# A change to a kernel

A Trainium2 kernel in Tile for eight cores. Each change is traced through the code before it is run; then its result is given, and at the end why.

## The inputs

From the reference program:

~~~python
D_MODEL = 1024
BATCH = 1
SEQ = 512
DEPTH = 1
NSA_HEADS = 16
NSA_KV_GROUPS = 2
NSA_HEADS_PER_GROUP = NSA_HEADS // NSA_KV_GROUPS
NSA_HEAD_DIM = 64
CMP_BLOCK = 32
CMP_STRIDE = 16
CMP_HIDDEN = 256
SLC_BLOCK = 64
SLC_TOPN = 16
WINDOW = 512
Q_BLOCK = 128
ROPE_THETA = 500000.0
ROPE_DIM = NSA_HEAD_DIM // 4
FORCED_SCORE = 1.0e4
RET_HEADS = 8
RET_KEY_DIM = 64
RET_VAL_DIM = 128
RET_CHUNK = 128
RET_ROPE_THETA = 10000.0
D_FF = 2816
EPS = 1e-6
GN_EPS = 1e-5
NEG_INF = -1e30
NSA_Q_W = NSA_HEADS * NSA_HEAD_DIM
NSA_KV_W = NSA_KV_GROUPS * NSA_HEAD_DIM
NSA_GATE_W = 3 * NSA_HEADS
RET_QK_W = RET_HEADS * RET_KEY_DIM
RET_V_W = RET_HEADS * RET_VAL_DIM
IN_WIDTHS = (NSA_Q_W, NSA_KV_W, NSA_KV_W, NSA_KV_W, NSA_KV_W, NSA_KV_W, NSA_KV_W,
             NSA_GATE_W, RET_QK_W, RET_QK_W, RET_V_W, RET_V_W, 2 * D_MODEL)
D_IN = sum(IN_WIDTHS)
kernel_name = "hybrid_nsa_retention_macaron"
_drawn_inputs = setup_float32
def setup_float32(seed: int = 0) -> dict:
    key = jax.random.key(0)
    ks = jax.random.split(key, 24)
    f32 = jnp.float32
    def w(k, shape, fan_in):
        return jax.random.normal(k, shape, f32) * (fan_in ** -0.5)
    def gain(k, shape):
        return 1.0 + 0.02 * jax.random.normal(k, shape, f32)
    L = DEPTH
    return {
        "x": jax.random.normal(ks[0], (BATCH, SEQ, D_MODEL), f32),
        "ffn1_norm": gain(ks[1], (L, D_MODEL)),
        "ffn1_w_gate": w(ks[2], (L, D_MODEL, D_FF), D_MODEL),
        "ffn1_w_up": w(ks[3], (L, D_MODEL, D_FF), D_MODEL),
        "ffn1_w_down": w(ks[4], (L, D_FF, D_MODEL), D_FF),
        "mix_norm": gain(ks[5], (L, D_MODEL)),
        "w_in": w(ks[6], (L, D_MODEL, D_IN), D_MODEL),
        "cmp_pos_emb": 0.1 * jax.random.normal(ks[7], (L, CMP_BLOCK, NSA_HEAD_DIM), f32),
        "cmp_k_w1": w(ks[8], (L, CMP_BLOCK * NSA_HEAD_DIM, CMP_HIDDEN), CMP_BLOCK * NSA_HEAD_DIM),
        "cmp_k_w2": w(ks[9], (L, CMP_HIDDEN, NSA_HEAD_DIM), CMP_HIDDEN),
        "cmp_v_w1": w(ks[10], (L, CMP_BLOCK * NSA_HEAD_DIM, CMP_HIDDEN), CMP_BLOCK * NSA_HEAD_DIM),
        "cmp_v_w2": w(ks[11], (L, CMP_HIDDEN, NSA_HEAD_DIM), CMP_HIDDEN),
        "ret_gn_gain": gain(ks[12], (L, RET_HEADS, RET_VAL_DIM)),
        "w_branch_nsa": w(ks[13], (L, NSA_Q_W, D_MODEL), NSA_Q_W),
        "w_branch_ret": w(ks[14], (L, RET_V_W, D_MODEL), RET_V_W),
        "w_out": w(ks[15], (L, D_MODEL, D_MODEL), D_MODEL),
        "ffn2_norm": gain(ks[16], (L, D_MODEL)),
        "ffn2_w_gate": w(ks[17], (L, D_MODEL, D_FF), D_MODEL),
        "ffn2_w_up": w(ks[18], (L, D_MODEL, D_FF), D_MODEL),
        "ffn2_w_down": w(ks[19], (L, D_FF, D_MODEL), D_FF),
        "final_norm": gain(ks[20], (D_MODEL,)),
    }
def setup_float32(seed=0):
    import zlib
    import numpy as np
    out = dict(_drawn_inputs(seed))
    spreads = {}
    factors = {'ffn1_norm': 5.488,
     'mix_norm': 4.097,
     'cmp_pos_emb': 46.688,
     'ret_gn_gain': 23.187,
     'ffn2_norm': 20.517,
     'final_norm': 25.781}
    for name, (base, spread) in spreads.items():
        noise = np.random.default_rng([zlib.crc32(name.encode()), seed]).standard_normal(out[name].shape)
        drawn = base * np.exp(spread * noise) if base else spread * noise
        out[name] = __import__('jax').numpy.asarray(drawn.astype(out[name].dtype))
    for name, factor in factors.items():
        out[name] = (out[name] * factor).astype(out[name].dtype)
    return out
def setup_inputs():
    return {k: jnp.asarray(v).astype(jnp.bfloat16) for k, v in setup_float32(0).items()}
~~~

## The kernel

This version passes the check below. Parts that the changes do not touch are left out, as marked.

~~~python
import numpy as np
import ml_dtypes
import concourse.bass as bass
import concourse.tile as tile
from concourse import mybir
from concourse.kernels.custom_comms.mesh import (
    tile_mesh_allgather_device,
    tile_mesh_alltoall_device,
    tile_mesh_einops_device,
)
GROUPS = [list(range(8))]
BF = mybir.dt.bfloat16
F32 = mybir.dt.float32
ACT = mybir.ActivationFunctionType
ALU = mybir.AluOpType
AX = mybir.AxisListType
S = 512
D = 1024
T = 256
NCH = 2
TOK = T // 8
FF = 352
EPS = 1e-6
GN_EPS = 1e-5
NEG = -1.0e30
CSLOT = (0, 32)
CN0 = (0, 15)
CNB = (15, 16)
MT = ((0, 128), (128, 128), (256, 96))
ALL = ("core_a", "core_b", "hbm")
def input_shard_spec():
    return {
        "ffn1_w_gate": (None, None, ALL),
        "ffn1_w_up": (None, None, ALL),
        "ffn1_w_down": (None, ALL, None),
        "w_branch_nsa": (None, None, ALL),
        "w_branch_ret": (None, None, ALL),
        "ffn2_w_gate": (None, None, ALL),
        "ffn2_w_up": (None, None, ALL),
        "ffn2_w_down": (None, ALL, None),
    }
P0 = ("eye", "et", "sel")
P1 = ("neg", "negT", "cau", "ncT", "ncq")
def _bf(a):
    return np.ascontiguousarray(np.asarray(a, dtype=np.float32)).astype(ml_dtypes.bfloat16)
def _tables():
# ... lines 47 to 55 left out
    for a in range(128):
        for b in range(128):
            bm[a, b] = 1.0 if a % 32 == b % 32 else 0.0
    t["bm"] = bm
    q = np.arange(128)[:, None]
# ... lines 61 to 65 left out
    for ch in range(2):
# ... lines 67 to 95 left out
    for ch in range(2):
# ... lines 97 to 106 left out
    for h in range(8):
        lg = np.log(1.0 - 2.0 ** (-5.0 - h))
        gq = np.exp((tok - 255.5) * lg)[:, None] * 64 ** -0.5
        gk = np.exp(-(tok - 255.5) * lg)[:, None]
        for i, g in enumerate((gq, gk)):
            rt[h, :, 0, i] = np.concatenate([c, c], 1) * g
# ... lines 113 to 119 left out
def kernel(tc, ins, outs):
# ... lines 121 to 124 left out
    grp = pid // 4
    from contextlib import ExitStack
    with ExitStack() as st:
        cst = st.enter_context(tc.sbuf_pool(name="cst", bufs=1))
        wk = st.enter_context(tc.sbuf_pool(name="wk", bufs=2))
        ps1 = st.enter_context(tc.psum_pool(name="ps1", bufs=8))
        def sb(shape, dt, name, tag=None):
            return cst.tile(shape, dt, name=name, tag=tag or name)
        ONE = {"ropeA8", "ropeB8", "ropeA32", "ropeB32", "junk", "junk2", "m1", "ow", "on", "a_", "h0", "x3", "G", "G0"}
        def wt(shape, dt, tag, bufs=None):
            bufs = 3 if tag == "yh" else bufs
            kw = {"bufs": bufs or (1 if tag in ONE else 2)}
            return wk.tile(shape, dt, name=tag, tag=tag, **kw)
        def bank(shape, dt=F32):
            return ps1.tile(shape, dt, name="s", tag="s")
        POOL = mybir.EngineType.Pool
        lastp = [None]
        def pooled(fn, *a, **k):
            if lastp[0] is None:
                r = fn(*a, **k)
            else:
                with tc.issue_after(lastp[0]):
                    r = fn(*a, **k)
            lastp[0] = next(i for i in reversed(nc.cur_bb.bb.instructions)
                            if i.engine == POOL and "RemoteWait" not in type(i).__name__)
            return r
        def bload(out, in_, *_):
            return nc.sync.dma_start(out=out, in_=in_)
        x0 = wt([128, 4, D], BF, "big")
        xv = ins["x"][0].rearrange("(t p) d -> p t d", p=128)
        for t in range(2):
            nc.sync.dma_start(out=x0[:, t, :], in_=xv[:, t, :])
        xs = sb([128, NCH, 256], BF, "xs")
        p0 = sb([128, 320], BF, "p0")
        g8 = sb([8, 128], BF, "g8")
        nc.scalar.dma_start(out=g8[:], in_=ins["ffn1_norm"][0].rearrange("(k p) -> k p", p=128))
        gT = sb([128, 8], F32, "gT")
        nc.scalar.dma_start(out=p0[:], in_=dr["p0"][:])
        eye = p0[:, 0:128]
        et = p0[:, 128:192].rearrange("p (a b) -> p a b", a=2)
        sel = p0[0:4, 192:320]
        wg1 = sb([128, 8, FF], BF, "wg1")
        wu1 = sb([128, 8, FF], BF, "wu1")
        wd1 = sb([128, 3, D], BF, "wd1")
        gu2 = []
        wd2 = sb([128, 3, D], BF, "wd2")
        def load_gu(n, wg, wu, lag):
            for t_, src in ((wg, ins[n + "_w_gate"]), (wu, ins[n + "_w_up"])):
                for h in range(2):
                    v = src[0].rearrange("(k p) c -> p k c", p=128)
                    bload(t_[:, 4 * h:4 * h + 4, :], v[:, 4 * h:4 * h + 4, :], lag)
        def load_d(n, wd, lag):
            first = bload(wd[:, 0:2, :], ins[n + "_w_down"][0, 0:256, :].rearrange("(m p) c -> p m c", p=128), lag)
            bload(wd[0:96, 2, :], ins[n + "_w_down"][0, 256:352, :], lag)
            return first
        load_gu("ffn1", wg1, wu1, 0)
        for t in range(2, 4):
            nc.sync.dma_start(out=x0[:, t, :], in_=xv[:, t, :])
        load_d("ffn1", wd1, 0)
        graw = sb([4, 4, 256], BF, "graw")
        posr = sb([32, 2, 64], BF, "posr")
        ca = sb([16, 2, 2, 16], F32, "ca")
        bm = sb([128, 128], F32, "bm")
        WT = sb([128, 8, 518], BF, "WT")
        WK = sb([128, 8, 768], BF, "WK")
        wv = ins["w_in"][0].rearrange("(k p) c -> p k c", p=128)
        def wsec(dst, cols, c0, n, s, stride, off):
            for i in range(s):
                bload(dst[:, :, cols + i * n:cols + (i + 1) * n],
                      wv[:, :, bass.ds(off + (c0 + i * stride), n)], 6)
        WF = sb([128, 8, 256], BF, "WF")
        for h in range(2):
# ... lines 197 to 214 left out
        pidp = nc.gpsimd.partition_id()
        def small_loads():
            for i, n in enumerate(("ffn1_norm", "mix_norm", "ffn2_norm", "final_norm")):
                src = ins[n][0] if n != "final_norm" else ins[n][:]
                pooled(nc.gpsimd.dma_start, out=graw[:, i, :], in_=src.rearrange("(j c) -> j c", j=4))
            pooled(nc.gpsimd.dma_start, out=bm[:], in_=dr["bm"][:])
        def small_loads2():
            for j in range(4):
                pooled(nc.gpsimd.dma_start, out=xs[32 * j:32 * j + 32, :, :],
                       in_=ins["x"][0].rearrange("(h t) c -> t h c", h=2)[bass.ds(pidp * TOK, TOK), :, 256 * j:256 * j + 256])
            for i in range(2):
                pooled(nc.gpsimd.dma_start, out=posr[:, i, :], in_=ins["cmp_pos_emb"][0])
            pooled(nc.gpsimd.dma_start, out=ca[:], in_=dr["ca"][:])
        gate = [None]
        def gated(d):
            tc.add_manual_dep(d.ins, gate[0].ins.name,
                              mybir.DependencyInfo(mybir.DependencyClass.Sync, mybir.DependencyReason.DATA), reason="pace")
        def loads1():
            gated(bload(nab[:], dr["nab"][:].rearrange("p (a t c) -> p a t c", a=2, t=4)))
            bload(kab[:], dr["kab"][bass.ds(pid, 1), :, :].rearrange("o p (c a d) -> p (o c) a d", c=2, a=2))
            wsec(WT, 256, 2864, 128, 2, 1024, pid * 128)
            wsec(WT, 512, 1792, 6, 1, 0, pid * 6)
            bload(rt[:], dr["rt"][bass.ds(pid, 1), :, :].rearrange("o p (a b c d) -> p (o a) b c d", a=4, b=2, c=2))
            bload(rgain[:], ins["ret_gn_gain"][0, bass.ds(pid, 1), :].broadcast_to([128, 128]))
            cw(0, 0, 8)
        def cw(i, l, n):
            v = ins[f"cmp_{'kv'[i]}_w1"][0].rearrange("(l d) c -> d l c", d=64)
            return bload(cw1[64 * i:64 * i + 64, l:l + n], v[:, l:l + n])
        def wf(i):
            return bload(WF[:, :, 128 * i:128 * i + 128], wv[:, :, bass.ds(4912 + 1024 * i + pid * 128, 128)])
        def loads1b():
            gated(cw(0, 8, 8))
            cw(0, 16, 16)
        def loads2():
            gated(cw(1, 0, 16))
            cw(1, 16, 16)
            for i, n in enumerate("kv"):
                bload(cw2[:, i], ins[f"cmp_{n}_w2"][0].rearrange("(a p) c -> p a c", p=128))
            bload(p1[:], dr["p1"][:])
            for i in range(2):
                bload(kaug[i][64:67, :], dr["oh"][:, i + 1, :])
            bload(kaugc[64:67, :], dr["oh"][:, 0, 0:128])
            wf(0)
        def loads3():
            gated(wf(1))
        def loads4():
            gated(bload(wbn[:], ins["w_branch_nsa"][0].rearrange("(k p) c -> p k c", p=128)))
            bload(wbr[:], ins["w_branch_ret"][0].rearrange("(k p) c -> p k c", p=128))
            for h in range(2):
                bload(wo[:, 2 * h:2 * h + 2, :], wov[:, 2 * h:2 * h + 2, :])
        def loads5():
            gated(bload(wo[:, 4:6, :], wov[:, 4:6, :]))
            bload(wo[:, 6:8, :], wov[:, 6:8, :])
        def ffn2_gu(i):
            w = sb([128, 8, FF], BF, ("wg2", "wu2")[i], tag=("wg1", "wu1")[i])
            gu2.append(w)
            v = ins["ffn2_w_" + ("gate", "up")[i]][0].rearrange("(k p) c -> p k c", p=128)
            gated(bload(w[:, 0:4, :], v[:, 0:4, :]))
            bload(w[:, 4:8, :], v[:, 4:8, :])
        def loads7():
            ffn2_gu(1)
            load_d("ffn2", wd2, 0)
        qaug = [sb([67, S], BF, f"qaug{h}") for h in range(2)]
        kaug = [sb([67, S], BF, f"kaug{b}") for b in range(2)]
        kaugc = sb([67, 128], BF, "kaugc")
        vaug = sb([128, 4, 2, 65], BF, "vaug")
        vaugc = sb([128, 65], BF, "vaugc")
        qr = sb([128, S], BF, "qrT")
        kr = sb([128, S], BF, "krT")
        vr = sb([128, 4, 128], BF, "vr")
        KV = [sb([128, S], BF, f"KV{h}") for h in range(2)]
        pos2 = sb([128, 32], BF, "pos2")
        gsp = sb([128, 4, 256], F32, "gsp")
        x1 = sb([128, NCH, 256], F32, "x1")
        x2 = sb([128, NCH, 256], F32, "x2")
        mhalf = sb([128, 1], F32, "mhalf")
        nc.gpsimd.memset(mhalf[:], -0.5)
        epst = sb([128, 1], F32, "epst")
        nc.gpsimd.memset(epst[:], D * EPS)
        d_ = wt([128, 1], F32, "dm")
# ... lines 295 to 297 left out
        def warm(n):
            p_ = bank([128, 512])
            for _ in range(n):
                nc.tensor.matmul(p_[:], wz[:, 0:128], wz[:], start=True, stop=True)
        def rsqrt_eps(out, v, eps):
            e_ = wt([128, 1], F32, "rse", 4)
            nc.vector.tensor_scalar(e_[:], v, eps, None, ALU.add)
            pooled(nc.gpsimd.tensor_tensor, out, e_[:], mhalf[:], ALU.pow)
        def ffn(hk, wg, wu, wd, ch, halves=False, tail=False):
            aT = wt([128, 3, T], BF, "a2")
            r_ = lambda v, o_: v.rearrange(o_ + " -> p r t s", r=8, t=2)
            pg = []
            if halves:
                for m in range(3):
                    pg.append(bank([128, 2, T]))
                for t in range(2):
                    for m, (o, n) in enumerate(MT):
                        for k in range(8):
                            nc.tensor.matmul(pg[m][0:n, 0, 128 * t:128 * t + 128], wg[:, k, o:o + n], hk(k)[:, 128 * t:128 * t + 128],
                                             start=k == 0, stop=k == 7)
                    yield f"h{t}"
            for m, (o, n) in enumerate(MT):
                if m == 2 and not halves:
                    continue
                p_ = pg[m] if halves else bank([128, 2, T])
                for i, w in enumerate((wg, wu)):
                    if i == 0 and halves:
                        continue
                    for k in range(8):
                        nc.tensor.matmul(p_[0:n, i, :], w[:, k, o:o + n], hk(k), start=k == 0, stop=k == 7)
                    if i == 0:
                        yield f"h{m}"
                sl = wt([128, T], BF, "sl")
                nc.scalar.activation(sl[0:n, :], p_[0:n, 0, :], ACT.Silu)
                gate[0] = nc.vector.tensor_tensor(r_(aT[0:n, m, :], "p (t r s)"), r_(sl[0:n, :], "p (r t s)"),
                                        r_(p_[0:n, 1, :], "p (r t s)"), ALU.mult)
                yield f"m{m}"
            if not halves:
                p_ = bank([128, 2, T])
                for k in range(8):
                    for w, o, n, at in ((wg, 256, 64, 0), (wg, 320, 32, 64), (wu, 320, 32, 96)):
                        nc.tensor.matmul(p_[at:at + n, 0, :], w[:, k, o:o + n], hk(k), start=k == 0, stop=k == 7)
                yield "h2"
                for k in range(8):
                    for t in range(2):
                        nc.tensor.matmul(p_[64 * t:64 * t + 64, 1, 0:128], wu[:, k, 256:320], hk(k)[:, 128 * t:128 * t + 128],
                                         start=k == 0, stop=k == 7)
                sl = wt([128, T], BF, "sl")
                sl2 = wt([128, T], BF, "sl2")
                for t in range(2):
                    nc.scalar.activation(sl[64 * t:64 * t + 64, 0:128], p_[0:64, 0, 128 * t:128 * t + 128], ACT.Silu)
                nc.scalar.activation(sl2[96:128, :], p_[64:96, 0, :], ACT.Silu)
                for t in range(2):
                    rows = slice(64 * t, 64 * t + 64)
                    nc.vector.tensor_tensor(r_(aT[0:64, 2, :], "p (t r s)")[:, 4 * t:4 * t + 4],
                                            sl[rows, 0:128].rearrange("p (r t s) -> p r t s", r=4, t=2),
                                            p_[rows, 1, 0:128].rearrange("p (r t s) -> p r t s", r=4, t=2), ALU.mult)
                gate[0] = nc.vector.tensor_tensor(r_(aT[64:96, 2, :], "p (t r s)"), r_(sl2[96:128, :], "p (r t s)"),
                                                  r_(p_[96:128, 0, :], "p (r t s)"), ALU.mult)
                yield "m2"
            if tail:
                sqrt_table()
            y = wt([128, 2, D], BF, "yh")
            z = wt([128, 2, D], BF, "z")
            for t in range(2):
                if tail and t:
                    cols = ((0, 512), (512, 256), (768, 256))
                    steps = [(n, m) for n in range(3) for m in range(3)]
                else:
                    cols = ((0, 512), (512, 512))
                    steps = [(n, m) for ms in ((0, 1), (2,)) for n in range(2) for m in ms]
                pn = [bank([128, 512]) for _ in cols]
                for n, m in steps:
                    kk = MT[m][1]
                    o, w = cols[n]
                    nc.tensor.matmul(pn[n][:, 0:w], aT[0:kk, m, 128 * t:128 * t + 128], wd[0:kk, m, o:o + w],
                                     start=m == 0, stop=m == 2)
                for n, (o, w) in enumerate(cols):
                    if n + 1 < len(cols):
                        nc.scalar.copy(y[:, t, o:o + w], pn[n][:, 0:w])
                    else:
                        gate[0] = nc.vector.tensor_copy(y[:, t, o:o + w], pn[n][:, 0:w])
                if tail:
                    pooled(tile_mesh_alltoall_device, tc, z[:, t, :], y[:, t, :],
                           "R (S p) f -> S (R p) f", replica_groups=GROUPS, stream=f"c{ch}_6{t}")
                if t == 0:
                    yield "d0"
            if not tail:
                pooled(tile_mesh_alltoall_device, tc, z[:].rearrange("p t f -> p (t f)"), y[:].rearrange("p t f -> p (t f)"),
                       "R (S p) f -> S (R p) f", replica_groups=GROUPS, stream=f"c{ch}_1")
            yield "d1"
            return z
        def sqrt_table():
            d_ = wt([128, 1], F32, "dm")
            nc.scalar.activation(d_[:], epst[:], ACT.Sqrt)
        def dsum(z, res, out):
            p_ = bank([128, 256])
            for t in range(2):
                for j in range(4):
                    nc.tensor.matmul(p_[32 * j:32 * j + 32, :], et[:, t, :], z[:, t, 256 * j:256 * j + 256],
                                     start=t == 0, stop=t == 1)
            nc.vector.scalar_tensor_tensor(out, p_[:], 0.5, res, ALU.mult, ALU.add)
        def sumsq(xin):
            junk = wt([128, 256], BF, "junk2")
            ss = wt([128, 1], F32, "ss2")
            nc.vector.scalar_tensor_tensor(junk[:], xin, 1.0, xin, ALU.mult, ALU.mult, accum_out=ss[:])
            return ss
        def rstd(ss):
            p_ = bank([128, 1])
            nc.tensor.matmul(p_[:], bm[:], ss[:], start=True, stop=True)
            rs = wt([128, 1], F32, "rs2")
            rsqrt_eps(rs[:], p_[:], D * EPS)
            return rs
        def norm_gather(xin, gi, ch, lab):
            ss = sumsq(xin)
            yield lab + "1"
            rs = rstd(ss)
            h = wt([128, 256], BF, "h2")
            nc.vector.scalar_tensor_tensor(h[:], xin, rs[:], gsp[:, gi, :], ALU.mult, ALU.mult)
            yield lab + "2"
            p_ = bank([128, 2, 4, TOK], BF)
            for c in range(2):
                nc.tensor.transpose(p_[:, c].rearrange("p j t -> p (j t)"), h[:, 128 * c:128 * c + 128], eye)
            hs = wt([128, 4, 2, TOK], BF, "hs")
            gate[0] = (nc.scalar.copy if lab == "e" else nc.vector.tensor_copy)(hs[:], p_[:].rearrange("p c j t -> p j c t"))
            hall = wt([128, 8, T], BF, "yh")
            pooled(tile_mesh_allgather_device, tc, hall[:].rearrange("p k (r t) -> p k r t", r=8),
                                       hs[:].rearrange("p j c t -> p (j c) t"), "R p k t -> S p k R t",
                                       replica_groups=GROUPS, stream=f"c{ch}_2")
            yield lab + "3"
            return hall, hs
        def rope(X, ta, tb, half, shp, pool, tag=""):
            A = wt(shp, F32, f"ropeA{half}{tag}")
            B = wt(shp, F32, f"ropeB{half}{tag}")
            def mul(*a):
                if pool:
                    return pooled(nc.gpsimd.tensor_tensor, *a)
                return nc.vector.tensor_tensor(*a)
            mul(A[:], X, ta, ALU.mult)
            mul(B[:][..., 0:half], X[..., half:2 * half], tb[..., 0:half], ALU.mult)
            mul(B[:][..., half:2 * half], X[..., 0:half], tb[..., half:2 * half], ALU.mult)
            mul(X, A[:], B[:], ALU.add)
        hT1 = wt([128, 8, S], BF, "big")
        def chain(ch):
            c0 = ch * T
            ti = 2 * ch
            es = []
            for t in (ti, ti + 1):
                junk = wt([128, D], BF, "junk")
                ss = wt([128, 1], F32, "ss")
                n = 512 if ch == 0 else D
                nc.scalar.activation(junk[:, 0:n], x0[:, t, 0:n], ACT.Square, scale=1.0 / 32, accum_out=ss[:])
                e_ = wt([128, 1], F32, "rse", 4)
                if ch == 0:
# ... lines 452 to 454 left out
                    nc.vector.scalar_tensor_tensor(e_[:], ss[:], EPS, sv[:], ALU.add, ALU.add)
                else:
                    nc.vector.tensor_scalar(e_[:], ss[:], EPS, None, ALU.add)
                rs = wt([128, 1], F32, "rs")
                pooled(nc.gpsimd.tensor_tensor, rs[:], e_[:], mhalf[:], ALU.pow)
                es.append(rs)
            yield "n0"
            hs_ = []
            for i, rs in enumerate(es):
                t = ti + i
                h = wt([128, D], BF, "h0", 2)
                if i and ch == 0:
                    nc.scalar.activation(h[:, 0:512], x0[:, t, 0:512], ACT.Copy, scale=rs[:])
                    nc.vector.tensor_scalar(h[:, 512:D], x0[:, t, 512:D], rs[:], None, ALU.mult)
                else:
                    nc.vector.tensor_scalar(h[:], x0[:, t, :], rs[:], None, ALU.mult)
                hs_.append(h)
            yield "n1"
            if ch == 0:
                p_ = bank([128, 8], BF)
                nc.tensor.transpose(p_[:], g8[:], eye[0:8, 0:8])
                nc.vector.tensor_copy(gT[:], p_[:])
            for i, h in enumerate(hs_):
                t = ti + i
                for a in range(2):
                    p_ = bank([128, 4, 128], BF)
                    for k in range(4):
                        nc.tensor.transpose(p_[:, k, :], h[:, 128 * (4 * a + k):128 * (4 * a + k) + 128], eye)
                    nc.vector.tensor_tensor(hT1[:, 4 * a:4 * a + 4, 128 * t:128 * t + 128], p_[:],
                                            gT[:, 4 * a:4 * a + 4].unsqueeze(2).broadcast_to([128, 4, 128]), ALU.mult)
                yield f"n2{'ab'[i]}"
            z = yield from ffn(lambda k: hT1[:, k, c0:c0 + T], wg1, wu1, wd1, ch, ch == 0)
            dsum(z, xs[:, ch, :], x1[:, ch, :])
            hall, hs = yield from norm_gather(x1[:, ch, :], 1, ch, "b")
            tg = wt([128, 2, 134], F32, "tg")
            G = wt([128, 2, 128], F32, "G")
            G0 = wt([128, 2, 128], F32, "G0")
            gm = wt([128, 2, T], F32, "gm")
            def vproj(t):
                p_ = bank([128, 262])
                for k in range(8):
                    nc.tensor.matmul(p_[:], hall[:, k, 128 * t:128 * t + 128], WT[:, k, 256:518], start=k == 0, stop=k == 7)
                nc.scalar.activation(tg[:, t, :], p_[:, 128:262], ACT.Tanh, scale=0.5)
                nc.scalar.copy(vr[:, ti + t, :], p_[:, 0:128])
                nc.scalar.copy(G0[:, t, :], p_[:, 128:256])
            def gains():
                pooled(nc.gpsimd.tensor_tensor, G0[:], G0[:], rgain[:].unsqueeze(1).broadcast_to([128, 2, 128]), ALU.mult)
                pooled(nc.gpsimd.tensor_tensor, G[:], G0[:], tg[:, :, 0:128], ALU.mult)
                pooled(nc.gpsimd.tensor_tensor, G[:], G[:], G0[:], ALU.add)
            extra[f"G{ch}"] = gains
            def mgate(i):
                pG = bank([128, T])
                for k in range(8):
                    nc.tensor.matmul(pG[:], WF[:, k, 128 * i:128 * i + 128], hall[:, k, :], start=k == 0, stop=k == 7)
                nc.scalar.activation(gm[:, i, :], pG[:], ACT.Tanh, scale=0.5)
            for i in range(2):
                extra[f"v{ch}{i}"] = lambda i=i: vproj(i)
                extra[f"g{ch}{i}"] = lambda i=i: mgate(i)
            p_ = bank([128, 192])
            for k in range(8):
# ... lines 515 to 517 left out
            pl = wt([128, 192], BF, "pl")
            nc.scalar.copy(pl[:], p_[:])
            rope(pl[0:64, 64:192].rearrange("p (x d) -> p x d", d=64)[:, :, 0:16],
                 kab[:, ch, 0, :].unsqueeze(1).broadcast_to([64, 2, 16]),
                 kab[:, ch, 1, :].unsqueeze(1).broadcast_to([64, 2, 16]), 8, [64, 2, 16], False, "k")
            yield "k1"
            pB = bank([64, 128], BF)
# ... lines 525 to 527 left out
            Y = wt([128, 8, 96], BF, "Y")
            Z = wt([128, 3, 8, 32], BF, "Z")
            def spread(eng, rows, c, src):
                o_ = Y[rows, :, c:c + 32].rearrange("p (g q) t -> p g q t", g=2)
                return eng(o_, src.rearrange("p (g t) -> p g t", g=2).unsqueeze(2).broadcast_to([o_.shape[0], 2, 4, 32]))
            spread(nc.scalar.copy, slice(0, 64), 64, pB[:, 0:64])
            spread(nc.vector.tensor_copy, slice(0, 128), 0, pA[:, 0:64])
            spread(nc.scalar.copy, slice(64, 128), 64, pB[:, 64:128])
            gate[0] = spread(nc.vector.tensor_copy, slice(0, 128), 32, pA[:, 64:128])
            pooled(tile_mesh_alltoall_device, tc, Z[:], Y[:].rearrange("p s (x t) -> p s x t", x=3), "R p S x t -> S p x R t", replica_groups=GROUPS, stream=f"c{ch}_7")
            yield "k2"
            nb_, n0, sl0 = CNB[ch], CN0[ch], CSLOT[ch]
            u = wt([128, 4, 16], F32, "gl_u")
            gl = wt([128, 4, 16], BF, "gl_g")
            pH = []
            def compress():
                pH.extend(bank([128, 2, 16]) for i in range(2))
                for hf in range(2):
                    for l in range(32):
                        o = 16 * (n0 + l // 16)
                        for i in range(2):
                            rows = slice(64 * i, 64 * i + 64)
                            nc.tensor.matmul(pH[i][:, hf, 0:nb_], cw1[rows, l, 128 * hf:128 * hf + 128],
                                             KV[l // 16][rows, o:o + 16 * nb_].rearrange("p (n l) -> p n l", l=16)[:, :, l % 16],
                                             start=l == 0, stop=l == 31)
                for i in range(2):
                    nc.scalar.activation(u[:, 2 * i:2 * i + 2, 0:nb_], pH[i][:, :, 0:nb_], ACT.Square)
            th = wt([128, 4, 16], F32, "gl_t")
            def gelu():
                nc.vector.tensor_scalar(u[:, :, 0:nb_], u[:, :, 0:nb_], 0.044715, 1.0, ALU.mult, ALU.add)
                for i in range(2):
                    nc.vector.tensor_tensor(u[:, 2 * i:2 * i + 2, 0:nb_], u[:, 2 * i:2 * i + 2, 0:nb_], pH[i][:, :, 0:nb_], ALU.mult)
                nc.scalar.activation(th[:, :, 0:nb_], u[:, :, 0:nb_], ACT.Tanh, scale=0.7978845608028654)
            def gelu2():
                for i in range(2):
                    nc.vector.scalar_tensor_tensor(gl[:, 2 * i:2 * i + 2, 0:nb_], th[:, 2 * i:2 * i + 2, 0:nb_], 1.0, pH[i][:, :, 0:nb_], ALU.add, ALU.mult)
            extra[f"p{ch}0"] = compress
            extra[f"p{ch}1"] = gelu
            extra[f"p{ch}2"] = gelu2
            pa = wt([128, 2, 256], BF, "pa")
            def kv_in():
                nc.vector.tensor_copy(kaug[0][0:64, c0:c0 + T].rearrange("p (r t) -> p r t", r=8), Z[0:64, 0])
                nc.scalar.copy(kaug[1][0:64, c0:c0 + T].rearrange("p (r t) -> p r t", r=8), Z[64:128, 0])
                for hf in range(2):
                    nc.vector.tensor_tensor(KV[hf][:, c0:c0 + T].rearrange("p (r u l) -> p r u l", r=8, u=2),
                                            Z[:, 2].rearrange("p r (u l) -> p r u l", u=2),
                                            pos2[:, 16 * hf:16 * hf + 16].unsqueeze(1).unsqueeze(1).broadcast_to([128, 8, 2, 16]), ALU.add)
                pV = bank([128, 2, 128], BF)
                for t in range(2):
                    nc.tensor.transpose(pV[:, t, :], Z[:, 1, 4 * t:4 * t + 4, :].rearrange("p r t -> p (r t)"), eye)
                nc.scalar.copy(vaug[:, ti:ti + 2, :, 0:64], pV[:].rearrange("p t (b d) -> p t b d", b=2))
            def turn(i):
                p_ = bank([128, T], BF)
                for t in range(2):
                    nc.tensor.transpose(p_[:, 128 * t:128 * t + 128], pa[:, t, 128 * i:128 * i + 128], eye)
                if i == 0:
                    nc.vector.tensor_copy(qaug[0][0:64, c0:c0 + T], p_[0:64, :])
                    nc.vector.tensor_copy(qaug[1][0:64, c0:c0 + T], p_[64:128, :])
                else:
                    nc.scalar.copy(qr[0:64, c0:c0 + T], p_[0:64, :])
                    nc.scalar.copy(kr[0:64, c0:c0 + T], p_[64:128, :])
            mxs = [wt([128, 2, 3], F32, "mx") for t in range(2)]
            def mscore(t, b, heads=(0, 1)):
                i = ti + t
                nk = 128 * (i + 1)
                for h in heads:
                    p_ = bank([128, 512])
                    qs = qaug[h][:, 128 * i:128 * i + 128]
                    nc.tensor.matmul(p_[:, 0:nk], qs, kaug[b][:, 0:nk], start=True, stop=False)
                    nc.tensor.matmul(p_[:, nk - 128:nk], eye, neg, start=False, stop=True)
                    nc.vector.tensor_reduce(mxs[t][:, h, 1 + b:2 + b], p_[:, 0:nk], AX.X, ALU.max)
            RT = {}
            def rscore():
                for j in range(ti + 2):
                    q0 = max(128 * j, c0)
                    n = c0 + T - q0
                    p_ = bank([128, T])
                    nc.tensor.matmul(p_[:, 0:n], kr[:, 128 * j:128 * j + 128], qr[:, q0:q0 + n], start=True, stop=True)
                    r = wt([128, T], BF, f"r{j}", 1)
                    if 128 * j >= c0:
                        nc.vector.tensor_tensor(r[:, 0:128], p_[:, 0:128], cau, ALU.mult)
                        if n > 128:
                            nc.scalar.copy(r[:, 128:n], p_[:, 128:n])
                    else:
                        nc.scalar.copy(r[:, 0:n], p_[:, 0:n])
                    RT[j] = (r, q0)
            extra[f"r{ch}"] = rscore
            extra[f"k{ch}"] = kv_in
            extra[f"q{ch}"] = lambda: turn(0)
            extra[f"t{ch}"] = lambda: turn(1)
            for t in range(2):
                for b in range(2):
                    extra[f"s{ch}{t}{b}"] = lambda t=t, b=b: mscore(t, b)
                    for h in range(2):
                        extra[f"s{ch}{t}{b}{h}"] = lambda t=t, b=b, h=h: mscore(t, b, (h,))
# ... lines 623 to 628 left out
            X = pa[:, :, 0:128].rearrange("p t (h d) -> p t h d", d=64)[:, :, :, 0:16]
# ... lines 630 to 632 left out
            X = pa[:, :, 128:256].rearrange("p t (h d) -> p t h d", d=64)
# ... lines 634 to 653 left out
            def cmax(t):
                p_ = bank([128, 2, 48])
                for h in range(2):
                    qs = qaug[h][:, 128 * (ti + t):128 * (ti + t) + 128]
                    nc.tensor.matmul(p_[:, h, :], qs, kaugc[:, 0:48], start=True, stop=False)
                    nc.tensor.matmul(p_[:, h, :], eye, ncq[:, ti + t, :], start=False, stop=True)
                nc.vector.tensor_reduce(mxs[t][:, :, 0], p_[:], AX.X, ALU.max)
                mb = wt([128, 2, 3], BF, "mb")
                nc.vector.tensor_scalar(mb[:], mxs[t][:], -1.0e29, -1.0, ALU.max, ALU.mult)
                return mb
            def maxrows(t, mb):
# ... lines 665 to 669 left out
                for h in range(2):
                    nc.scalar.copy(qaug[h][64:67, cs], pM[64:67, h, :])
                p_ = bank([128, 128])
                for j in range(i + 1):
# ... lines 674 to 683 left out
            def exps(t, st_):
# ... lines 685 to 687 left out
                E = {}
                for u in range(0, len(blocks), 2):
# ... lines 690 to 693 left out
                    for x, (b, j) in enumerate(two):
                        for h in range(2):
                            ks = kaug[b - 1][:, 128 * j:128 * j + 128] if b else kaugc[:]
                            last = b > 0 and j < i
                            nc.tensor.matmul(p_[:, x, h, :], ks, qaug[h][:, cs], start=True, stop=last)
                            if not last:
                                nc.tensor.matmul(p_[:, x, h, :], eye, ncT[:, cs] if b == 0 else negT, start=False, stop=True)
                    e = wt([128, 2, 2, 128], BF, f"e{t}_{u}", 1)
                    nc.scalar.activation(e[:, 0:len(two)], p_[:, 0:len(two)], ACT.Exp, scale=0.125)
# ... lines 703 to 710 left out
            def values(t, E, ro):
# ... lines 712 to 714 left out
                for h in range(2):
                    for b in range(3):
                        nj = i + 1 if b else 1
                        for j in range(nj):
                            v = vaug[:, j, b - 1, :] if b else vaugc[:]
                            nc.tensor.matmul(po[:, 3 * h + b, :], E[b, j][:, h, :], v, start=j == 0, stop=j == nj - 1)
                pR = bank([128, 128], BF)
                nc.tensor.transpose(pR[:], ro[:], eye)
                nc.scalar.copy(ar[:, 1, :], pR[:])
                den = wt([128, 6], F32, "den")
                nc.vector.tensor_scalar(den[:], po[:, :, 64], 1e-20, None, ALU.max)
# ... lines 726 to 732 left out
            def gather(t, ar, ow):
                pAT = bank([128, 128])
                for b in range(3):
                    nc.tensor.matmul(pAT[:], ow[:, b].rearrange("p h d -> p (h d)"), eye, start=b == 0, stop=b == 2)
                gate[0] = nc.vector.tensor_scalar(ar[:, 0, :], pAT[:], 0.5, None, ALU.mult)
                arall = arbig[:, t]
                pooled(tile_mesh_allgather_device, tc, arall.rearrange("p r a t -> p r (a t)"), ar[:].rearrange("p a t -> p (a t)"),
                       "R p f -> S p R f", replica_groups=GROUPS, stream=f"c{ch}_3{t}")
                return arall
# ... lines 742 to 751 left out
            def values0(st_=st0):
                vals.extend(values(0, *st_))
            def gather0():
                alls[0] = gather(0, *vals)
            extra[f"y{ch}0"] = values0
            extra[f"a{ch}0"] = gather0
            yield "ex0"
            st1 = maxrows(1, mb)
# ... lines 760 to 762 left out
            st1 = values(1, *st1)
            yield "av1"
            alls[1] = gather(1, *st1)
            yield "ag1"
            mT = wt([128, 8, TOK], BF, "mT")
            mTf = mT[:].rearrange("p s t -> p (s t)")
            for t in range(2):
                cs = slice(128 * t, 128 * t + 128)
                pm = bank([128, 2, 128])
                for a, w in enumerate((wbn, wbr)):
                    for r in range(8):
                        nc.tensor.matmul(pm[:, a, :], w[:, r, :], alls[t][:, r, a, :], start=r == 0, stop=r == 7)
                m1 = wt([128, 2, 128], F32, "m1")
                nc.vector.scalar_tensor_tensor(m1[:], gm[:, :, cs], 1.0, pm[:], ALU.add, ALU.mult)
                gate[0] = nc.vector.tensor_tensor(mTf[:, cs], m1[:, 0, :], m1[:, 1, :], ALU.add)
                if t == 0:
                    yield "br0"
            mall = wt([128, 8, TOK], BF, "mall")
            pooled(tile_mesh_alltoall_device, tc, mall[:], mT[:], "R p S f -> S p R f", replica_groups=GROUPS, stream=f"c{ch}_4")
            yield "br1"
            p_ = bank([128, 256])
            for r in range(8):
                for j in range(4):
                    nc.tensor.matmul(p_[32 * j:32 * j + 32, :], mall[:, r, :], wo[:, r, 256 * j:256 * j + 256], start=r == 0, stop=r == 7)
            nc.vector.scalar_tensor_tensor(x2[:, ch, :], p_[:], 0.5, x1[:, ch, :], ALU.mult, ALU.add)
            hall, _ = yield from norm_gather(x2[:, ch, :], 2, ch, "e")
            z = yield from ffn(lambda k: hall[:, k, :], gu2[0], gu2[1], wd2, ch, False, ch == 1)
            x3 = wt([128, 256], F32, "x3")
            dsum(z, x2[:, ch, :], x3[:])
            ss = sumsq(x3[:])
            yield "g1"
            ob = wt([128, 256], BF, "ob")
            if ch:
                p_ = bank([128, 1])
                nc.tensor.matmul(p_[:], bm[:], ss[:], start=True, stop=True)
                rs = wt([128, 1], F32, "rs2")
                nc.scalar.activation(rs[:], p_[:], ACT.Sqrt, bias=epst[:])
                nc.vector.reciprocal(rs[:], rs[:])
                nc.vector.scalar_tensor_tensor(ob[:], x3[:], rs[:], gsp[:, 3, :], ALU.mult, ALU.mult)
            else:
                rs = rstd(ss)
                nc.vector.scalar_tensor_tensor(ob[:], x3[:], rs[:], gsp[:, 3, :], ALU.mult, ALU.mult)
            oall = wt([128, 8, 256], BF, "z")
            for q in range(2 if ch else 1):
                ps = slice(64 * q, 64 * q + 64) if ch else slice(0, 128)
                pooled(tile_mesh_allgather_device, tc, oall[ps], ob[ps], "R p f -> S p R f", replica_groups=GROUPS, stream=f"c{ch}_5{q}")
            yield "g2"
            ov = outs[0][0, ch * T:(ch + 1) * T, :].rearrange("(r t) (j c) -> j t r c", t=TOK, j=4)
            for j in range(4):
                d = (nc.sync if j % 2 or ch == 0 else nc.scalar).dma_start(out=ov[j], in_=oall[32 * j:32 * j + 32, :, :])
                if ch == 0 and j == 0:
                    gated(d)
            yield "st"
        def setup0():
            for f, v in ((kaugc[0:64, :], 0.0), (vaugc[:], 0.0), (vaugc[:, 64:65], 1.0), (qaug[0][64:67, :], 0.0),
                         (qaug[1][64:67, :], 0.0), (qr[64:128, :], 0.0), (kr[64:128, :], 0.0), (vaug[:, :, :, 64:65], 1.0)):
                pooled(nc.gpsimd.memset, f, v)
        def exp_table():
            d_ = wt([128, 1], F32, "dm")
            nc.scalar.activation(d_[:], mhalf[:], ACT.Exp)
        def setup1():
            for a in range(2):
                p_ = bank([128, 2, 256])
                nc.tensor.matmul(p_[:].rearrange("p a c -> p (a c)"), sel, graw[:, 2 * a:2 * a + 2, :].rearrange("p a c -> p (a c)"),
                                 start=True, stop=True)
                nc.vector.tensor_scalar(gsp[:, 2 * a:2 * a + 2, :], p_[:], 32.0, None, ALU.mult)
        def setup2():
            p_ = bank([128, 32], BF)
            nc.tensor.transpose(p_[:], posr[:].rearrange("p i d -> p (i d)"), eye[0:32, 0:32])
            nc.vector.tensor_copy(pos2[:], p_[:])
        extra = {"setup0": setup0, "setup1": setup1, "loads1": loads1, "loads1b": loads1b, "loads4": loads4, "loads5": loads5, "loads6": lambda: ffn2_gu(0), "loads7": loads7, "loads2": loads2, "loads3": loads3, "setup2": setup2, "small1": small_loads, "small2": small_loads2, "exp": exp_table}
        hooks = {}
        chains = [chain(0), chain(1)]
        def run(ch, last):
            for lab in chains[ch]:
                if lab == last:
                    return
            raise AssertionError(last)
        ORDER = (
            "0:n0 0:n1 0:n2a 0:n2b 0:h0 small1 0:h1 1:n0 0:m0 0:m1 1:n1 small2 0:m2 1:n2a 1:n2b 0:d0 0:d1 loads1 setup0 setup1",
            "1:m0 1:h1 0:b1 1:m1 0:b2 1:h2 1:m2 0:b3 loads1b setup2 1:d0 0:k1 1:d1 0:k2 loads2 exp",
            "0:c2a 0:c2b 0:ra v00 v01 0:rb 1:b1 k0 1:b2 q0 t0 p00 1:b3 loads3 p01 p02 1:k1 s000 s001 r0 0:c7 G0 g00 0:c8 1:k2 loads4 0:cm0 s010 s011 1:c2a 0:px0 g01 0:cm1 1:c2b 0:ex0 1:ra 0:px1 y00 k1 v10 q1 a00 loads5 1:rb 0:ex1",
            "s100 s101 0:av1 p10 0:ag1 loads6 p11 t1 v11 0:br0 p12 r1 1:c7 G1 0:br1 loads7 1:c8 s1100 1:cm0 s1101 g10 1:px0 s111 0:e1 1:cm1 1:ex0 0:e2 1:px1 y10 0:e3 1:ex1",
            "a10 g11 1:av1 0:h0 1:ag1 0:m0 1:br0 0:h1 1:br1 0:m1 1:e1 0:h2 1:e2 0:m2 1:e3 0:d0 0:d1",
            "1:m0 1:h1 0:g1 1:m1 0:g2 1:h2 1:d1 0:st 1:st",
        )
        warm(11)
        with tc.manual_schedule(engines={mybir.EngineType.PE, mybir.EngineType.Activation, mybir.EngineType.DVE, mybir.EngineType.SP}):
            for w in " ".join(ORDER).split():
                if w in extra:
                    extra[w]()
                elif w[0] == "w":
                    warm(int(w[1:]))
                else:
                    run(int(w[0]), w[2:])
~~~

## The check

Each version is built for the chip and then run in the instruction-level simulator with its race detector on. The run must end, and the outputs must be finite and agree with the reference within bounds. A version can fail by a data race, a semaphore race, a deadlock, NaN or inf, wrong values, a read of memory that it has not written, or a refusal by the build. The simulator fills memory that was never written with NaN and refuses most reads of bytes that still belong to an earlier tile. Tile gives a tile its slot at its first write; tiles of one tag take their slots in the order in which the code first writes them, while other ready work may be reordered; a deadlock over slots is found when the kernel is built. The race detector takes semaphore waits and drains, with what follows from them, as order. Queue order serves between TensorE's matmuls and transposes, except in the row-tile case below; on another engine it does not order a compute instruction's write after an earlier compute instruction's read, whatever the distance. It also counts as data races, when nothing orders them, two engines on one PSUM bank and 32-partition quadrant, reads included; two matmuls from different row tiles of one tiling mode into one bank and quadrant; and two Pool instructions in which different Q7 cores both read or both write the same 16 partitions, the cores being counted from each operand's start partition. A wait on an engine's compute instruction covers its earlier compute instructions. Most reads of SBUF or PSUM bytes last written under another tensor's name are refused, padding included.

## Change 1, to the kernel above

~~~diff
--- before.py
+++ after.py
@@ -167,7 +167,7 @@
         wu1 = sb([128, 8, FF], BF, "wu1")
         wd1 = sb([128, 3, D], BF, "wd1")
         gu2 = []
-        wd2 = sb([128, 3, D], BF, "wd2")
+        dn2 = []
         def load_gu(n, wg, wu, lag):
             for t_, src in ((wg, ins[n + "_w_gate"]), (wu, ins[n + "_w_up"])):
                 for h in range(2):
@@ -273,7 +273,8 @@
             bload(w[:, 4:8, :], v[:, 4:8, :])
         def loads7():
             ffn2_gu(1)
-            load_d("ffn2", wd2, 0)
+            dn2.append(sb([128, 3, D], BF, "wd2", tag="wd1"))
+            load_d("ffn2", dn2[0], 0)
         qaug = [sb([67, S], BF, f"qaug{h}") for h in range(2)]
         kaug = [sb([67, S], BF, f"kaug{b}") for b in range(2)]
         kaugc = sb([67, 128], BF, "kaugc")
@@ -333,10 +334,10 @@
                                         r_(p_[0:n, 1, :], "p (r t s)"), ALU.mult)
                 yield f"m{m}"
             if not halves:
+                wx = gx[0 if wg is wg1 else 1]
                 p_ = bank([128, 2, T])
                 for k in range(8):
-                    for w, o, n, at in ((wg, 256, 64, 0), (wg, 320, 32, 64), (wu, 320, 32, 96)):
-                        nc.tensor.matmul(p_[at:at + n, 0, :], w[:, k, o:o + n], hk(k), start=k == 0, stop=k == 7)
+                    nc.tensor.matmul(p_[:, 0, :], wx[:, k, :], hk(k), start=k == 0, stop=k == 7)
                 yield "h2"
                 for k in range(8):
                     for t in range(2):
@@ -370,7 +371,7 @@
                 for n, m in steps:
                     kk = MT[m][1]
                     o, w = cols[n]
-                    nc.tensor.matmul(pn[n][:, 0:w], aT[0:kk, m, 128 * t:128 * t + 128], wd[0:kk, m, o:o + w],
+                    nc.tensor.matmul(pn[n][:, 0:w], aT[0:kk, m, 128 * t:128 * t + 128], wd[0][0:kk, m, o:o + w],
                                      start=m == 0, stop=m == 2)
                 for n, (o, w) in enumerate(cols):
                     if n + 1 < len(cols):
@@ -387,6 +388,11 @@
                        "R (S p) f -> S (R p) f", replica_groups=GROUPS, stream=f"c{ch}_1")
             yield "d1"
             return z
+        gx = [sb([128, 8, 128], BF, f"gx{i}") for i in range(2)]
+        def mix(i):
+            g, u_ = (gu2 if i else (wg1, wu1))
+            nc.scalar.copy(gx[i][:, :, 0:96], g[:, :, 256:352])
+            nc.vector.tensor_copy(gx[i][:, :, 96:128], u_[:, :, 320:352])
         def sqrt_table():
             d_ = wt([128, 1], F32, "dm")
             nc.scalar.activation(d_[:], epst[:], ACT.Sqrt)
@@ -483,7 +489,7 @@
                     nc.vector.tensor_tensor(hT1[:, 4 * a:4 * a + 4, 128 * t:128 * t + 128], p_[:],
                                             gT[:, 4 * a:4 * a + 4].unsqueeze(2).broadcast_to([128, 4, 128]), ALU.mult)
                 yield f"n2{'ab'[i]}"
-            z = yield from ffn(lambda k: hT1[:, k, c0:c0 + T], wg1, wu1, wd1, ch, ch == 0)
+            z = yield from ffn(lambda k: hT1[:, k, c0:c0 + T], wg1, wu1, [wd1], ch, ch == 0)
             dsum(z, xs[:, ch, :], x1[:, ch, :])
             hall, hs = yield from norm_gather(x1[:, ch, :], 1, ch, "b")
             tg = wt([128, 2, 134], F32, "tg")
@@ -786,7 +792,7 @@
                     nc.tensor.matmul(p_[32 * j:32 * j + 32, :], mall[:, r, :], wo[:, r, 256 * j:256 * j + 256], start=r == 0, stop=r == 7)
             nc.vector.scalar_tensor_tensor(x2[:, ch, :], p_[:], 0.5, x1[:, ch, :], ALU.mult, ALU.add)
             hall, _ = yield from norm_gather(x2[:, ch, :], 2, ch, "e")
-            z = yield from ffn(lambda k: hall[:, k, :], gu2[0], gu2[1], wd2, ch, False, ch == 1)
+            z = yield from ffn(lambda k: hall[:, k, :], gu2[0], gu2[1], dn2, ch, False, ch == 1)
             x3 = wt([128, 256], F32, "x3")
             dsum(z, x2[:, ch, :], x3[:])
             ss = sumsq(x3[:])
@@ -830,7 +836,7 @@
             p_ = bank([128, 32], BF)
             nc.tensor.transpose(p_[:], posr[:].rearrange("p i d -> p (i d)"), eye[0:32, 0:32])
             nc.vector.tensor_copy(pos2[:], p_[:])
-        extra = {"setup0": setup0, "setup1": setup1, "loads1": loads1, "loads1b": loads1b, "loads4": loads4, "loads5": loads5, "loads6": lambda: ffn2_gu(0), "loads7": loads7, "loads2": loads2, "loads3": loads3, "setup2": setup2, "small1": small_loads, "small2": small_loads2, "exp": exp_table}
+        extra = {"x1": lambda: mix(0), "x2": lambda: mix(1), "setup0": setup0, "setup1": setup1, "loads1": loads1, "loads1b": loads1b, "loads4": loads4, "loads5": loads5, "loads6": lambda: ffn2_gu(0), "loads7": loads7, "loads2": loads2, "loads3": loads3, "setup2": setup2, "small1": small_loads, "small2": small_loads2, "exp": exp_table}
         hooks = {}
         chains = [chain(0), chain(1)]
         def run(ch, last):
@@ -839,11 +845,11 @@
                     return
             raise AssertionError(last)
         ORDER = (
-            "0:n0 0:n1 0:n2a 0:n2b 0:h0 small1 0:h1 1:n0 0:m0 0:m1 1:n1 small2 0:m2 1:n2a 1:n2b 0:d0 0:d1 loads1 setup0 setup1",
+            "0:n0 0:n1 0:n2a 0:n2b 0:h0 small1 0:h1 1:n0 0:m0 0:m1 1:n1 small2 0:m2 1:n2a 1:n2b x1 0:d0 0:d1 loads1 setup0 setup1",
             "1:m0 1:h1 0:b1 1:m1 0:b2 1:h2 1:m2 0:b3 loads1b setup2 1:d0 0:k1 1:d1 0:k2 loads2 exp",
             "0:c2a 0:c2b 0:ra v00 v01 0:rb 1:b1 k0 1:b2 q0 t0 p00 1:b3 loads3 p01 p02 1:k1 s000 s001 r0 0:c7 G0 g00 0:c8 1:k2 loads4 0:cm0 s010 s011 1:c2a 0:px0 g01 0:cm1 1:c2b 0:ex0 1:ra 0:px1 y00 k1 v10 q1 a00 loads5 1:rb 0:ex1",
             "s100 s101 0:av1 p10 0:ag1 loads6 p11 t1 v11 0:br0 p12 r1 1:c7 G1 0:br1 loads7 1:c8 s1100 1:cm0 s1101 g10 1:px0 s111 0:e1 1:cm1 1:ex0 0:e2 1:px1 y10 0:e3 1:ex1",
-            "a10 g11 1:av1 0:h0 1:ag1 0:m0 1:br0 0:h1 1:br1 0:m1 1:e1 0:h2 1:e2 0:m2 1:e3 0:d0 0:d1",
+            "a10 g11 1:av1 x2 0:h0 1:ag1 0:m0 1:br0 0:h1 1:br1 0:m1 1:e1 0:h2 1:e2 0:m2 1:e3 0:d0 0:d1",
             "1:m0 1:h1 0:g1 1:m1 0:g2 1:h2 1:d1 0:st 1:st",
         )
         warm(11)
~~~

### Trace

1. Hunks in order.
   - `wd2 = sb(...)` is replaced by the list `dn2`. One 6144-byte slot per partition goes.
   - `loads7` makes `sb([128, 3, D], BF, "wd2", tag="wd1")` in the one-buffer pool `cst`, appends it and loads it.
   - In `ffn`, three column-tiled matmuls per k become one 128-column matmul from `wx`, into `p_[:, 0, :]`.
   - The down projection reads `wd[0][0:kk, m, o:o + w]`.
   - `gx` adds two tiles of 8·128·2 = 2048 bytes. `mix(i)` fills columns 0:96 on ACT and 96:128 on DVE.
   - The first `ffn` call passes `[wd1]`, the second `dn2`.
   - `extra` gains `x1` and `x2`. `ORDER` places `x1` after `1:n2b` and `x2` after `1:av1`.

2. Space: 6144 bytes go and 4096 come, so each partition uses 2048 bytes less. No sum is needed.

3. Is there an unready name? `ffn` is a generator that first runs from `ORDER`, after `gx`, `mix` and `chains` exist. `run` is reached only when `w in extra` fails, so `x1` and `x2` call `mix`. The tile variables `x1` and `x2` are not dictionary keys and do not collide. `g, u_ = (gu2 if i else (wg1, wu1))` needs two entries in `gu2`. `loads6` appends index 0 and `loads7` index 1, both in the fourth string of `ORDER`, while `x2` stands in the fifth. The `dn2[0]` entry also comes from `loads7`, before `0:d0`. The names are bound in time.

4. Which column goes to which PSUM row? Before, `wg` 256:320 went to rows 0–63, `wg` 320:352 to rows 64–95, and `wu` 320:352 to rows 96–127. In `gx`, columns 0:96 hold `g[:, :, 256:352]`, so columns 0–63 are gate 256:320 and columns 64–95 are gate 320:352. Columns 96:128 hold `u_[:, :, 320:352]`. Output row r is column r of the stationary operand, so the rows agree. For k = 0, 3 and 7 the operand is `wx[:, k, :]` with 128 contraction rows and 128 columns, against `hk(k)` of 256 columns. The output is 256 fp32 = 1024 bytes, within one bank. The copies keep bf16, so no value is rounded again.

5. Does each later reader still find its rows? ACT reads `p_[0:64, 0, ...]` for the first gate half and `p_[64:96, 0, :]` for the 32 gate columns. DVE reads `p_[96:128, 0, :]` for up. These are the rows just placed. The remaining up columns 256:320 still come from `wu[:, k, 256:320]` into `p_[64t:64t+64, 1, 0:128]`.

6. Can the accumulation bits break? The Trainium skill's PSUM page says that a `first_mm` matmul clears bits, not data, over the whole 2 KiB bank in the quadrants written. The merged group starts at k = 0 by clearing all four quadrants, accumulates at k = 1..7, and ends before the second group begins. There is no other open group in its bank, since `p_` is its own bank tile. The second group then clears bits in quadrants 0–1 (t = 0) and 2–3 (t = 1). Column block 0 keeps its data and receives no further matmul. Within the second group the two t values hold disjoint quadrants, so neither start clears the other's bits. Every matmul here contracts over all 128 rows, so no two row tiles meet in the bank.

7. Is `gx` fully written before it is read? The 128 columns are 96 + 32, for all 8 k and 128 partitions. `gx[0]` is read in chain 1's first `ffn` on the way to `1:h2`, in the second string; `x1` is in the first. Chain 0's first `ffn` has `halves` true and skips it. `gx[1]` is read at `0:h2` (fifth string) and `1:h2` (sixth); `x2` comes earlier in the fifth. Selection is `gx[0 if wg is wg1 else 1]`: the ffn1 call passes the object `wg1` itself, and the ffn2 call passes `gu2[0]`, a different tile object although it shares a tag. PE reads what ACT and DVE wrote, and Tile traces both write-read pairs and sets the semaphores.

8. Do the two writers collide? ACT writes bytes 0–191 of each 256-byte k row and DVE bytes 192–255. They are disjoint, in SBUF, and each source is only read. Both are plain copies, legal for the engines, with all operands starting at partition 0. ACT's Copy is among the functions present in every table set, so no table switch affects its result.

9. Are the sources of `mix` alive? For `x1`, `load_gu("ffn1", ...)` writes both k halves of `wg1` and `wu1`, all 352 columns. The next occupant of `wg1` comes at `loads6` and of `wu1` at `loads7`, after `x1` and after chain 1's ffn1 matmuls. For `x2`, `ffn2_gu` writes k 0:4 and 4:8 of both successors, and the copies carry read dependencies on those DMAs.

10. Can the `wd1` slot be overwritten early? `wd1` is last read by chain 1's down projection, finished by `1:d1` in the second string. `loads7` stands in the fourth, so the first write of `wd2` waits on the release of a tile whose readers all lie earlier. `wd` is read as rows 0:128 for m = 0 and 1 and rows 0:96 for m = 2. `load_d` writes `wd[:, 0:2, :]` and `wd[0:96, 2, :]`, exactly those bytes under the new name. Rows 96–127 of m = 2 are never read.

11. Can a slot or queue cycle form? In `loads7`, SP first waits for the gate of `ffn2_gu(1)` and for `wu1`'s release, then for `wd1`'s. Those readers are PE work by `1:d1` and the `x1` copies. The gates of `loads6` and `loads7` are instructions already traced, before `x2`. ACT and DVE stop at `x2` for these loads, but nothing the loads need is queued behind `x2`: the wanted PE, ACT and DVE work is all in earlier strings. SP's output DMAs at `0:st` stand after both loads. There is no back edge.

12. Do new neighbours matter? `x2` sits between `1:av1` and `0:h0`; its DVE copy does not set `gate[0]`, so pacing dependencies are unchanged. `mix` uses no Pool instruction, so the `issue_after` chain in `pooled` is the same.

13. Left-out lines 197 to 214 lie among tile declarations, and whether they mention `wd2` cannot be seen; nothing printed still uses that name. The riskiest new access is the DMA into the shared `wd1` slot, closed by `1:d1` standing before `loads7` in `ORDER`. Next is the PE read of `gx[1]`, closed by `x2` before `0:h2`. No fault follows from any step, so the forecast is that the version passes.

Verdict before the run: it passes the check (chance of passing: 93 in 100).

### Result

The version passed the check.

## Why change 1 passed

A near version was refused by the build:

~~~text
ValueError: Not enough space for pool "wk" with 91.6875 kb per partition, max_allocated=0 in MemoryType.SB. There was 90.65625 kb per partition left
Pool allocated at kernel.py:141
~~~

From that version to this one:

~~~diff
--- before.py
+++ after.py
@@ -168,5 +168,5 @@
         wd1 = sb([128, 3, D], BF, "wd1")
         gu2 = []
-        wd2 = sb([128, 3, D], BF, "wd2")
+        dn2 = []
         def load_gu(n, wg, wu, lag):
             for t_, src in ((wg, ins[n + "_w_gate"]), (wu, ins[n + "_w_up"])):
@@ -274,5 +274,6 @@
         def loads7():
             ffn2_gu(1)
-            load_d("ffn2", wd2, 0)
+            dn2.append(sb([128, 3, D], BF, "wd2", tag="wd1"))
+            load_d("ffn2", dn2[0], 0)
         qaug = [sb([67, S], BF, f"qaug{h}") for h in range(2)]
         kaug = [sb([67, S], BF, f"kaug{b}") for b in range(2)]
@@ -371,5 +372,5 @@
                     kk = MT[m][1]
                     o, w = cols[n]
-                    nc.tensor.matmul(pn[n][:, 0:w], aT[0:kk, m, 128 * t:128 * t + 128], wd[0:kk, m, o:o + w],
+                    nc.tensor.matmul(pn[n][:, 0:w], aT[0:kk, m, 128 * t:128 * t + 128], wd[0][0:kk, m, o:o + w],
                                      start=m == 0, stop=m == 2)
                 for n, (o, w) in enumerate(cols):
@@ -489,5 +490,5 @@
                                             gT[:, 4 * a:4 * a + 4].unsqueeze(2).broadcast_to([128, 4, 128]), ALU.mult)
                 yield f"n2{'ab'[i]}"
-            z = yield from ffn(lambda k: hT1[:, k, c0:c0 + T], wg1, wu1, wd1, ch, ch == 0)
+            z = yield from ffn(lambda k: hT1[:, k, c0:c0 + T], wg1, wu1, [wd1], ch, ch == 0)
             dsum(z, xs[:, ch, :], x1[:, ch, :])
             hall, hs = yield from norm_gather(x1[:, ch, :], 1, ch, "b")
@@ -792,5 +793,5 @@
             nc.vector.scalar_tensor_tensor(x2[:, ch, :], p_[:], 0.5, x1[:, ch, :], ALU.mult, ALU.add)
             hall, _ = yield from norm_gather(x2[:, ch, :], 2, ch, "e")
-            z = yield from ffn(lambda k: hall[:, k, :], gu2[0], gu2[1], wd2, ch, False, ch == 1)
+            z = yield from ffn(lambda k: hall[:, k, :], gu2[0], gu2[1], dn2, ch, False, ch == 1)
             x3 = wt([128, 256], F32, "x3")
             dsum(z, x2[:, ch, :], x3[:])
~~~

The easiest break was space. `gx` adds two tiles of 8 · 128 · 2 = 2048 bytes, 4 KiB per partition. The near version kept `wd2 = sb([128, 3, D], BF, "wd2")` as its own 6 KiB slot beside them. The build's message says `wk` needed 91.6875 kb and 90.65625 were left: 1.03125 short.

What fits it is `dn2.append(sb([128, 3, D], BF, "wd2", tag="wd1"))`. Same-tag tiles of the pool `cst` (`bufs=1`) share one slot, so 6 KiB return: about 96.66 left by this sum, 4.97 spare. No run prints that figure. Without `gx` the earlier kernel fitted by about 2.97 on the same sum.

Sharing creates the next risk, a load over live `wd1` weights. The last readers of `wd1` are chain 1's down-projection matmuls, issued by `1:d1` in the second string; `loads7` stands in the fourth. Tile makes the new tile's first write wait for release of the old one, and no wanted reader is queued behind that load.

The merged matmul keeps the row map: `gx` columns 0:96 are gate 256:352 and 96:128 are up 320:352. `x1` precedes `1:h2`, and `x2` precedes `0:h2`, so `gx` is filled before each read.

The trace in hindsight. The forecast was right. Step 2 decided the space question: 3 · 1024 · 2 = 6144 bytes freed against 2 · 2048 = 4096 added, so 2048 fewer; the near version's refusal shows the saving was needed. Step 10 covers the slot reuse the saving depends on, and steps 4, 6 and 7 cover the merged matmul. Step 13 set aside the left-out lines 197 to 214, noting that a use of `wd2` there could not be seen; the pass settles that no such use breaks the build. The pass also settles, at the build and in the simulator, the order and slot questions of steps 9 to 11; it says nothing of a chip.

To carry over. When a change adds resident tiles and pays for them by giving a later tile an earlier tile's tag, sum the bytes added and freed, then check that the earlier tile's last reader stands before the later tile's first write in the issue order.
